# A change to a kernel

A Trainium2 kernel in raw Bass. Each change is traced through the code before it is run; then its result is given, and at the end why.

## The inputs

From the reference program:

~~~python
D_MODEL = 1024
BATCH = 1
SEQ = 256
DEPTH = 2
CHUNK = 64
N_A = DEPTH // 2
N_B = DEPTH - N_A
N_DENSE = (DEPTH + 1) // 2
N_MOE = DEPTH // 2
GMLP_CHUNK = 128
A_FFN = 6 * D_MODEL
A_HALF = A_FFN // 2
A_GROUPS = 8
A_GROUP_DIM = A_HALF // A_GROUPS
B_HEAD_DIM = 64
B_HEADS = D_MODEL // B_HEAD_DIM
Q_BLOCK = 128
D_FF = ((8 * D_MODEL // 3 + 255) // 256) * 256
N_EXPERTS = 8
TOP_K = 2
D_EXPERT = 7 * D_MODEL // 2
RMS_EPS = 1e-6
NEG_INF = -1e30
HEAD_DIM = 64
ROT_DIM = HEAD_DIM // 4
ROPE_THETA = 500000.0
DIL_GROUPS = ((128, 1), (512, 4), (2048, 16))
HEADS_PER_DIL_GROUP = 2
N_HEADS_A = len(DIL_GROUPS) * HEADS_PER_DIL_GROUP
N_HEADS_B = 6
N_HEADS_M = 4
MOBA_BLOCK = 256
MOBA_TOPK = 3
MOBA_Q_CHUNK = 32
N_MEM = 256
D_FF_2 = 4 * D_MODEL
N_BRANCH = 3
WIDTH_A = N_HEADS_A * HEAD_DIM
WIDTH_A_OUT = HEADS_PER_DIL_GROUP * HEAD_DIM
WIDTH_B = N_HEADS_B * HEAD_DIM
WIDTH_M = N_HEADS_M * HEAD_DIM
D_IN = 3 * WIDTH_A + 3 * WIDTH_B + WIDTH_M + N_BRANCH * D_MODEL
def setup_inputs(seed=0):
    out = dict(first_inputs(seed))
    for name, value in second_inputs(seed + 1).items():
        if name != "x":
            out[name + "_2"] = value
    return out
def setup_inputs(seed=0):
    import zlib
    import numpy as np
    out = dict(_drawn_inputs(seed))
    spreads = {}
    factors = {'a_v_norm_g': 3.173,
     'kv_norm_g': 8.0,
     'kv_b_f': 3.658,
     'k_norm_g': 3.925,
     'b_norm_g': 4.478,
     'q_norm_g': 8.0,
     'norm_mix_2': 3.945,
     'norm_mem_2': 8.0}
    for name, (base, spread) in spreads.items():
        noise = np.random.default_rng([zlib.crc32(name.encode()), seed]).standard_normal(out[name].shape)
        drawn = base * np.exp(spread * noise) if base else spread * noise
        out[name] = jnp.asarray(drawn.astype(out[name].dtype))
    for name, factor in factors.items():
        out[name] = (out[name] * factor).astype(out[name].dtype)
    return out
~~~

## The kernel

This version passes the check below. Parts that the changes do not touch are left out, as marked.

~~~python
import itertools
from contextlib import ExitStack
import concourse.bass as bass
from concourse import mybir
F32 = mybir.dt.float32
F32R = mybir.dt.float32r
BF16 = mybir.dt.bfloat16
I32 = mybir.dt.int32
U32 = mybir.dt.uint32
ALU = mybir.AluOpType
ACT = mybir.ActivationFunctionType
AX = mybir.AxisListType
P = 128
S = 256
NT = S // P
D = 1024
KC = D // P
BANK = 512
# ... lines 19 to 30 left out
NS = D_EXP // BANK
SLOTS = P
# ... lines 33 to 41 left out
UNIT = 2048
RING = 3
AHEAD = RING - 1
E_RAW = 7
# ... lines 46 to 101 left out
T_NUM, T_BANK, T_PREV = {}, {}, {}
def number_fills():
    last = [None, None]
    for where, keys in (("first", T_FIRST), ("layer", T_LAYER)):
        if where == "layer":
            last = [None, None]
        for n, k in enumerate(keys):
            bank = k[-1] % 2
            T_NUM[k] = n + (len(T_FIRST) if where == "layer" else 0)
            T_BANK[k] = bank
            T_PREV[k] = last[bank]
            last[bank] = k
# ... lines 114 to 125 left out
XRS = {k: n for n, k in enumerate(["O0", "Y0", "Y"])}
H_STAGE = {k: n for n, k in enumerate(["A", "F", "B", "X", "U"])}
N_STEP = N_EXP * NS
def expert_units():
    keys = []
    for g in range(N_STEP):
        keys += [("up", g, j) for j in range(4)]
        if g >= 1:
            keys += [("dn", g - 1, i) for i in range(2)]
    return keys + [("dn", N_STEP - 1, i) for i in range(2)]
EXPERT = expert_units()
N_EU = len(EXPERT)
EU = {k: n for n, k in enumerate(EXPERT)}
assert N_EU % RING == 0 and N_EU % E_RAW == 0
# ... lines 140 to 189 left out
def program(nc, x, mem, cst_d, masks_d, sml_d, gv_d, gm_d, gfin_d, a_w_spatial, kv_f, m_w_router, w_first, w_expert,
            w_layer, y_rows, out):
    ctx = ExitStack()
    with ctx:
        def sb(name, shape, dt=F32):
            return ctx.enter_context(nc.sbuf_tensor(name, shape, dt))
        def sem(name):
            return ctx.enter_context(nc.semaphore(name))
# ... lines 198 to 206 left out
        x_hi = sb("x_hi", [P, KC, S], F32R)
        x_lo = sb("x_lo", [P, KC, S], F32R)
        t_hi = sb("t_hi", [P, KC, S], F32R)
        t_lo = sb("t_lo", [P, KC, S], F32R)
# ... lines 211 to 213 left out
        qz, qzr = two_views("qz", [P, HEADS, S])
        kT, kTr = two_views("kT", [P, KC, S])
# ... lines 216 to 237 left out
        ones2 = cst[:, C_ONES:C_ONES + S]
# ... lines 239 to 261 left out
        comb = qzr[:, 4, :]
        ye_hi = qzr[:, 5:9, :].rearrange("p k n -> p (k n)")
        ye_lo = qzr[:, 9:13, :].rearrange("p k n -> p (k n)")
# ... lines 265 to 292 left out
        Y = ctx.enter_context(nc.psum_tensor("Y", [P, 4, BANK], F32))
        U = ctx.enter_context(nc.psum_tensor("U", [P, 2, BANK], F32))
        T = ctx.enter_context(nc.psum_tensor("T", [P, 2, BANK], F32))
        logit_bank = Y[:, 0:2, :].rearrange("p a n -> p (a n)")
# ... lines 297 to 299 left out
        def pair(n):
            return [U[:, t, :] for t in range(NT)] if n % 2 == 0 else [Y[:, t, :] for t in range(NT)]
        side = [Y[:, NT + t, :] for t in range(NT)]
        def branch_banks(br):
            return {0: [Y[:, 0, :], Y[:, 1, :]], 2: [U[:, 0, :], U[:, 1, :]], 1: [Y[:, 2, :], Y[:, 3, :]]}[br]
# ... lines 305 to 310 left out
        def gather_bank(m, f):
            if m == 0 and f >= 2:
                return T[:, 3 - f, :]
            return Y[:, 3 - f % 2, :]
# ... lines 315 to 426 left out
        e_loaded = [sem(f"e_loaded{i}") for i in range(E_RAW)]
        e_hi = sem("e_hi")
        e_lo = sem("e_lo")
        e_used = sem("e_used")
# ... lines 431 to 451 left out
        e_last_hi = sem("e_last_hi")
        e_last = sem("e_last")
        e_scat = sem("e_scat")
# ... lines 455 to 474 left out
        def unturned_banks(c):
            return [Y[:, 0:2, 0:S], Y[:, 2:4, 0:S]] if c == 1 else [U[:, 0:2, 0:S], T[:, 0:2, 0:S]]
# ... lines 477 to 493 left out
        def spatial_bank(j):
            return (T[:, 0, 0:A_GD], T[:, 1, 0:A_GD], Y[:, 2, 0:A_GD], Y[:, 3, 0:A_GD])[j % 4]
# ... lines 496 to 502 left out
        def turned_heads(name, g, half):
            bank = layer_bank(g) if name == "qT2" else T[:, T_BANK[name, g], :]
            return bank[half * HD:(half + 1) * HD, :].rearrange("p (k n) -> p k n", k=2)
# ... lines 506 to 542 left out
        def expert_slot(k):
            return k % RING
        def e_raw(k):
            i = k % E_RAW
            return slab(2 + i) if i < E_RAW - RING else raw[:, i - (E_RAW - RING), :]
        @block.sync
        def _(sp):
# ... lines 550 to 561 left out
            sp.sem_inc(e_lo, E_RAW)
            npass = sp.alloc_register("npass")
            with sp.Fori(0, npass) as ps:
                base = sp.snap(ps * N_EU)
                for k in range(N_EU):
                    if k == E_RAW - RING:
                        sp.wait_ge(lo_ready, N_FIRST)
                    sp.wait_ge(e_lo, base + (k + 1))
                    sp.dma_start(e_raw(k), w_expert[k]).then_inc(e_loaded[k % E_RAW], 16)
# ... lines 571 to 573 left out
            units = sp.snap(passes * N_EU + (E_RAW - RING + 1))
            for l in range(DEPTH):
                for u in range(N_FIRST, N_FIRST + N_LAYER):
                    if l == 0 and u < N_FIRST + RING:
                        sp.wait_ge(e_lo, units + (u - N_FIRST))
# ... lines 579 to 586 left out
            sp.dma_start(out[0, P:S, 0:BANK], xr[:, 1, 0:BANK]).then_inc(s_out, 16)
            sp.wait_ge(xr_ready, xr_no("O0") + DEPTH * 2 + 2)
            sp.dma_start(out[0, P:S, BANK:D], xr[:, 1, BANK:D]).then_inc(s_out, 16)
# ... lines 590 to 641 left out
        def _(act):
# ... lines 643 to 746 left out
            def split_o1(dest, g, l=None):
                act.wait_ge(o1_scaled, half_no(g, l))
                act.activation(dest[:, chunks_of(g, l), P:S], turned_rows(1, g, l), ACT.Copy).then_inc(o1_hi, 1)
# ... lines 750 to 778 left out
            for kc in range(KC):
# ... lines 780 to 783 left out
                act.activation(x_hi[:, kc, :], T[:, kc % 2, q // 2 * S:(q // 2 + 1) * S], ACT.Copy,
# ... lines 785 to 875 left out
            act.sem_inc(e_used, RING)
# ... lines 877 to 880 left out
            def output(e):
# ... lines 882 to 885 left out
                for n in range(2):
                    last = act.activation(y_sb[:, n * BANK:(n + 1) * BANK], Y[:, n, :], ACT.Copy)
# ... lines 888 to 892 left out
            with act.Fori(0, npass) as ps:
# ... lines 894 to 897 left out
                base = act.snap(ps * N_EU)
                ld = act.snap(ps * (N_EU // E_RAW * 16))
                step0 = act.snap(ps * N_STEP)
                k = 0
                def e_hi_next():
                    nonlocal k
                    s = expert_slot(k)
                    act.wait_ge(e_loaded[k % E_RAW], ld + (k // E_RAW + 1) * 16)
                    act.wait_ge(e_used, base + (k + 1))
# ... lines 907 to 919 left out
                for g in range(N_STEP):
                    e, s = g // NS, g % NS
                    if s == 1 and e >= 1:
                        e_ahead(EU["up", g, 0])
                        act.wait_ge(e_used, base + (EU["dn", g - 2, 1] + 1 + RING))
                        output(e)
                    if g == 0:
                        e_ahead(EU["up", 0, 1])
                        second_expert((3,))
                        e_ahead(EU["up", 0, 2])
                        act.wait_ge(e_used, base + RING)
                        output(0)
                        act.wait_ge(e_used, base + (EU["up", 0, 1] + 1 + RING))
                        act.activation(gu[:, 0, :], U[:, 0, :], ACT.Silu).then_inc(e_silu, 1)
                    if g == 1:
                        e_ahead(EU["up", 1, 1])
                        second_expert((2,))
                    e_ahead(EU["up", g, 3])
                    if g >= 1:
                        act.wait_ge(e_used, base + (EU["up", g, 3] + 1 + RING))
                        act.wait_ge(e_hid, step0 + g)
                        act.activation(gu[:, 0, :], U[:, 0, :], ACT.Silu).then_inc(e_silu, 1)
                        e_ahead(EU["dn", g - 1, 1] - (1 if g == N_STEP - 1 else 0))
# ... lines 943 to 956 left out
            act.wait_ge(e_used, passes * N_EU + 1)
# ... lines 958 to 960 left out
            act.activation(ye_hi[:, 0:BANK], Y[:, 0, :], ACT.Copy).then_inc(e_last_hi, 1)
            act.wait_ge(e_used, passes * N_EU + RING)
            act.activation(ye_hi[:, BANK:D], Y[:, 1, :], ACT.Copy).then_inc(e_last_hi, 1)
# ... lines 964 to 1024 left out
        def _(dve):
# ... lines 1026 to 1080 left out
            def split_o0(hi_d, lo_d, l=None):
                dve.wait_ge(o0_turned, 1 if l is None else l + 2)
                for g in range(2):
                    c = half_of(g, l)
                    dve.tensor_tensor(xr[:, 0, c], xr[:, 0, c], Y[:, g, 0:c.stop - c.start], ALU.mult).then_inc(o0_scaled, 1)
# ... lines 1086 to 1101 left out
            def split_o1(hi_d, lo_d, g, l=None):
                dve.wait_ge(o1_hi, half_no(g, l))
                k = chunks_of(g, l)
                dve.tensor_tensor(lo_d[:, k, P:S], turned_rows(1, g, l), hi_d[:, k, P:S].bitcast(F32),
# ... lines 1106 to 1133 left out
            def mlp_unturned(l):
# ... lines 1135 to 1139 left out
                for c in range(1, NU):
                    if c == 1:
                        ahead(("mu", 1, 0), l)
                        dve.wait_ge(m_row, l + 1)
                        dve.tensor_copy(rs_row, T[:, 1, 0:S]).then_inc(m_rsb, 1)
# ... lines 1145 to 1148 left out
                    for p in range(2):
# ... lines 1150 to 1155 left out
                        dve.scalar_tensor_tensor(gu[:, p, :].rearrange("p (b n) -> p b n", b=2), unturned_banks(c)[p], 0.0,
                                                 rs_row.unsqueeze(1).to_broadcast([P, 2, S]),
# ... lines 1158 to 1186 left out
            def add_tile(t):
                for n in range(2):
                    hs = h[:, t, n * BANK:(n + 1) * BANK]
                    last = dve.tensor_tensor(hs, hs, Y[:, 2 * t + n, :], ALU.add)
# ... lines 1191 to 1193 left out
            def softmax(items, beside, ready, finish, l=None):
                for i in range(-1, len(items)):
# ... lines 1196 to 1200 left out
                    if i + 1 < len(items):
# ... lines 1202 to 1205 left out
                        for bank in range(2 if n > 1 else 1):
                            j = slice(bank * per, min((bank + 1) * per, n)) if n > 1 else slice(0, 1)
# ... lines 1208 to 1227 left out
            for kc in range(KC):
                u, q = kc // 4, kc % 4
                dve.wait_ge(na_hi, kc + 1)
                dve.scalar_tensor_tensor(x_lo[:, kc, :], T[:, kc % 2, q // 2 * S:(q // 2 + 1) * S],
# ... lines 1232 to 1321 left out
            order(dve.tensor_copy(fe[0:HEADS, :], T[0:HEADS, 0, S:2 * S]))
            dve.tensor_tensor(fz[0:HEADS, :], T[0:HEADS, 0, 0:S], fe[0:HEADS, :], ALU.mult).then_inc(t_done, 1)
# ... lines 1324 to 1410 left out
            dve.memset(comb.bitcast(F32), 0.0).then_inc(e_comb, 1)
# ... lines 1412 to 1468 left out
            def add_gated(e, j, bank):
                hs = h[:, j // 2, j % 2 * BANK:(j % 2 + 1) * BANK]
                return dve.scalar_tensor_tensor(hs, bank, gates[:, j // 2, e:e + 1], hs, ALU.mult, ALU.add)
# ... lines 1472 to 1506 left out
            with dve.Fori(0, npass) as ps:
                back0 = dve.snap(ps * (16 * 2 * NT))
                y_step0 = dve.snap(ps * Y_STEPS)
                base = dve.snap(ps * N_EU)
# ... lines 1511 to 1513 left out
                def e_lo_next():
                    nonlocal k
                    s = expert_slot(k)
                    dve.wait_ge(e_hi, base + (k + 1))
                    dve.tensor_tensor(w_lo[:, s, :], e_raw(k), w_hi[:, s, :].bitcast(F32), ALU.subtract).then_inc(e_lo, 1)
# ... lines 1519 to 1530 left out
                for g in range(N_STEP):
                    e, s = g // NS, g % NS
                    if s == 1 and e >= 1:
                        e_ahead(EU["up", g, 0])
                    if s == 0 and e % 2 == 1 and e + 1 < N_EXP:
                        dispatch((e + 1) // 2)
                    if g == 0:
                        e_ahead(EU["up", 0, 2])
                        second_expert((3,))
                    if g == 1:
                        e_ahead(EU["up", 1, 1])
                        second_expert((2,))
                    e_ahead(EU["up", g, 3] - (1 if g < 2 else 0))
                    dve.wait_ge(e_silu, step0 + (g + 1))
                    if g == 0:
                        dve.wait_ge(e_used, base + (EU["up", 0, 3] + 1 + RING))
                    dve.tensor_tensor(pr[:, 0, :], gu[:, 0, :], U[:, 1, :], ALU.mult).then_inc(e_hid, 1)
                    if g >= 1:
                        e_ahead(EU["dn", g - 1, 1] - (1 if g == N_STEP - 1 else 0))
                    else:
                        e_ahead(EU["up", 0, 3])
# ... lines 1552 to 1564 left out
                    if (e, s) == (N_EXP - 1, turn_step):
                        dve.wait_ge(e_turn, ps + 1)
                        dve.tensor_copy(comb, Y[:, 2, 0:S]).then_inc(e_comb, 1)
# ... lines 1568 to 1579 left out
            for b in range(2):
                c = slice(b * BANK, (b + 1) * BANK)
                dve.wait_ge(e_last_hi, b + 1)
                dve.tensor_tensor(ye_lo[:, c], Y[:, b, :], ye_hi[:, c].bitcast(F32), ALU.subtract).then_inc(e_last, 1)
            for l in range(DEPTH):
# ... lines 1585 to 1591 left out
                def add_last(t):
                    if l > 0:
                        return add_tile(t)
                    dve.wait_ge(e_scat, t + 1)
                    add_gated(N_EXP - 1, 2 * t, Y[:, 2 * t, :])
                    dve.wait_ge(e_scat, t + 3)
                    return add_gated(N_EXP - 1, 2 * t + 1, Y[:, 2 * t + 1, :])
# ... lines 1599 to 1719 left out
            for n in range(2):
# ... lines 1721 to 1725 left out
                dve.tensor_tensor(h[:, 1, c], h[:, 1, c], Y[:, NT + n, :], ALU.add).then_inc(h_done, 1)
# ... lines 1727 to 1738 left out
        def _(pe):
# ... lines 1740 to 1796 left out
            def down_tile(key, t, a_hi, a_lo, first, final, between=None):
                s = unit_slot(UNITS[key])
                tok = slice(t * P, (t + 1) * P)
                for q in range(2):
                    if q == 1 and between is not None:
                        between()
                    for n in range(2):
                        w = slice(q * D + n * BANK, q * D + (n + 1) * BANK)
                        last = products(Y[:, 2 * t + n, :], a_hi[:, q, tok], a_lo[:, q, tok], w_hi[:, s, w], w_lo[:, s, w],
# ... lines 1806 to 1812 left out
            def down_by_columns(key, t, a_hi, a_lo):
                s = unit_slot(UNITS[key])
                tok = slice(t * P, (t + 1) * P)
                for n in range(2):
                    for q in range(2):
                        w = slice(q * D + n * BANK, q * D + (n + 1) * BANK)
                        last = products(Y[:, 2 * t + n, :], a_hi[:, q, tok], a_lo[:, q, tok], w_hi[:, s, w], w_lo[:, s, w],
# ... lines 1820 to 1823 left out
            def down_last_two(keys, parts, between, l=None, split=None):
                for t in range(NT):
                    for m, key in enumerate(keys):
# ... lines 1827 to 1836 left out
                        elif m == 1:
# ... lines 1838 to 1840 left out
            def out_moved(key, second, of_tile1, between, l=None):
                part = lambda i: (x_hi[:, 2 * i:2 * i + 2, :], x_lo[:, 2 * i:2 * i + 2, :])
                for t, i in ((0, 0), (0, 1), (1, 0), (1, 1)):
# ... lines 1844 to 1848 left out
                    elif (t, i) == (0, 1):
# ... lines 1850 to 1853 left out
                    elif t == 0:
# ... lines 1855 to 1867 left out
            def turn_rows(name, rows, l=None, groups=4, start=0):
                for g in range(start, groups):
                    bank = fill((name, g), l)
                    t, k0, tok = token_tile(g)
                    for i in range(4):
                        c = (k0 + i) * P
                        last = pe.transpose(bank[:, i * P:(i + 1) * P], rows[:, t, c:c + P], ident)
                    last.then_inc(t_filled, 3 if (name, g) == ("nKV", 3) else 1)
            def turn_hidden(key, chunks, l=None):
                pe.wait_ge(hid_ready, hid(key, l))
                for b in range(chunks // 2):
                    k = (*key, b) if chunks == 4 else key
                    bank = fill(k, l)
                    for i in range(2):
                        for t in range(NT):
                            c = (2 * b + i) * P
                            last = pe.transpose(bank[:, i * S + t * P:i * S + (t + 1) * P], pr[:, t, c:c + P], ident)
# ... lines 1885 to 1889 left out
            def up_unturned(c, l):
                for hf in range(2):
                    if (c, hf) == (1, 1):
                        pe.wait_ge(m_diag, l + 1)
                        pe.matmul(T[:, 1, 0:S], ones, rs_diag, start=True, stop=True).then_inc(m_row, 1)
                    s = unit_slot(UNITS["mu", c, hf])
                    pe.wait_ge(lo_ready, used(("mu", c, hf), l))
                    for b in range(4):
# ... lines 1898 to 1904 left out
                        bank = unturned_banks(c)[b // 2][:, b % 2, :]
                        for q in range(4):
                            kc = 4 * hf + q
                            w = slice(q * BANK + b * P, q * BANK + (b + 1) * P)
                            pe.matmul(bank, w_hi[:, s, w], x_hi[:, kc, :], start=kc == 0, stop=False)
                            pe.matmul(bank, w_hi[:, s, w], x_lo[:, kc, :], start=False, stop=False)
                            last = pe.matmul(bank, w_lo[:, s, w], x_hi[:, kc, :], start=False, stop=kc == KC - 1)
# ... lines 1912 to 1973 left out
            def spatial():
                for j in range(NT * A_GROUPS):
# ... lines 1976 to 1979 left out
                    elif j >= 4:
# ... lines 1981 to 1983 left out
            def turn_o0(chunks, l=None):
                pe.wait_ge(*((xr_ready, xr_no("O0")) if l is None else (o0_ready, l + 1)))
                for c in range(chunks):
                    last = turn_scale(Y[:, c // 4, c % 4 * P:(c % 4 + 1) * P], 0, c, l)
                last.then_inc(o0_turned, 1)
            def turn_scale(bank, t, c, l):
                rows = gate_t[:, t, :] if l is None else xr[:, 1, :]
                return pe.transpose(bank, rows[:, c * P:(c + 1) * P], ident)
# ... lines 1992 to 1996 left out
            def softmax(items, value, beside, l=None):
                def logits(i):
# ... lines 1999 to 2017 left out
                    for n, head, kp, kt, v, mask, forget in tiles:
# ... lines 2019 to 2025 left out
                        elif halves:
# ... lines 2027 to 2069 left out
            def keep_warm(n, bank=U[:, 0, :]):
                for i in range(n):
                    pe.matmul(bank, t_lo[:, 6, 0:P], t_lo[:, 4:6, :].rearrange("p k n -> p (k n)"), start=True, stop=True)
            def turn_x(groups):
                for g in groups:
                    bank = fill(("nA", g))
                    for i in range(2):
                        for t in range(NT):
# ... lines 2078 to 2082 left out
                            last = pe.transpose(bank[:, i * S + t * P:i * S + (t + 1) * P], h[:, t, c:c + P], ident)
# ... lines 2084 to 2089 left out
            for c in range(NA):
# ... lines 2091 to 2105 left out
                if c == 2:
                    pe.wait_ge(s_wsp, 16)
                    for i in range(2):
                        bank = fill(("wsT", i))
                        for q in range(4):
                            last = pe.transpose(bank[:, q * P:(q + 1) * P], ws[:, 4 * i + q, :], ident)
# ... lines 2112 to 2115 left out
            def forget_rows():
                pe.wait_ge(f_wf, 1)
                bank = fill(("fT", 0))
                for kc in range(KC):
                    w_f = [wf2[:, kc, n * HEADS:(n + 1) * HEADS] for n in range(2)]
                    for n, (w, part) in enumerate(((w_f[0], x_hi), (w_f[0], x_lo), (w_f[1], x_hi))):
                        last = pe.matmul(bank[0:HEADS, 0:S], w, part[:, kc, :],
# ... lines 2123 to 2125 left out
                for t in range(NT):
                    last = pe.matmul(bank[0:HEADS, S + t * P:S + (t + 1) * P], ones[:, 0:HEADS], diag[:, t, :], start=True, stop=True)
                last.then_inc(t_filled, 1)
            def turn_heads(name, rows, groups):
                for g in groups:
                    before = odd_no(name, g) - 2
                    if before > 0:
                        pe.wait_ge(odd_done, before)
                    bank = fill((name, g))
                    for i in range(2):
                        for t in range(NT):
                            c = (2 * g + i) * P
                            last = pe.transpose(bank[:, i * S + t * P:i * S + (t + 1) * P], rows[:, t, c:c + P], ident)
                    last.then_inc(t_filled, 1)
            for n in range(4):
                if n == 0:
                    up_moved(QKVG[0], pair(0), "nKV", h, h_tile("F"))
                else:
                    if n == 2:
                        pe.wait_ge(t_done, filled(("nB", 1)))
                        forget_rows()
                    if n >= 2:
                        pe.wait_ge(proj_out, proj(QKVG[n]) - 2)
                    for hf in range(2):
                        up_unit(QKVG[n], hf, pair(n), *((x_hi, x_lo) if QKVG[n][0] == "kv" else (t_hi, t_lo)))
                        if n == 1 and hf == 0:
                            turn_rows("nB", h, groups=2)
                        if n == 3 and hf == 0:
                            pe.wait_ge(v_ready, NT + 1)
                            turn_heads("kT", k_t, range(2))
            turn_heads("kT", k_t, range(2, 4))
            for hf in range(2):
                beside_unit(("kv", 2), hf, True, x_hi, x_lo)
            pe.wait_ge(proj_out, proj(("bi", 1)))
            up_unit(("kv", 3), 0, pair(0), x_hi, x_lo)
            pe.wait_ge(v_ready, NT + 2)
            turn_heads("qT", q_t, range(2))
            pe.wait_ge(lo_ready, used(("kv", 3, 1)))
            up_tile(("kv", 3), 1, 0, pair(0), x_hi, x_lo)
            turn_heads("qT", q_t, range(2, 4))
            up_tile(("kv", 3), 1, 1, pair(0), x_hi, x_lo).then_inc(unit_used, 1)
            pe.wait_ge(t_done, filled(("qT", 3)))
            pe.wait_ge(odd_done, odd_no("qT", 3))
            pe.wait_ge(s_ncum, 32)
            pe.wait_ge(s_zero, 1)
            pe.wait_ge(s_bf, 2)
            def beside1(i):
                for n in BESIDE1[i + 1]:
                    u, t = n // NT, n % NT
                    beside_half(("bi", 2 + u // 2), u % 2, t, t_hi, t_lo, signal=bi_tile0 if n == 6 else None)
            softmax(ITEMS1, lambda tile: v_t[:, tile[2], tile[3][1] * HD:(tile[3][1] + 1) * HD], beside1)
            pe.wait_ge(o0_done, half_no(1))
            out_moved("bo", lambda: turn_o1(1), lambda g: pe.wait_ge(o1_done, g + 1), lambda: turn_first("nM", h, h_tile("B")))
            pe.wait_ge(r_wr, 1)
            for t in range(NT):
                if t == 1:
                    h_tile("B")(1)
                    turn_rows("nM", h, start=2)
                    keep_warm(7, Y[:, 2, :])
                pe.wait_ge(t_done, filled(("nM", 2 * t + 1)))
                for n, part in enumerate((x_hi, x_lo)):
                    for kc in range(KC):
                        last = pe.matmul(U[:, t, 0:2 * N_EXP], part[:, kc, t * P:(t + 1) * P], wr2[:, kc, :],
                                         start=n == 0 and kc == 0, stop=n == 1 and kc == KC - 1)
            last.then_inc(r_logits, 1)
            keep_warm(9, Y[:, 2, :])
            pe.wait_ge(r_chosen, 1)
            pe.matmul(U[:, 0, 16:16 + N_EXP], tri, chosen[:, 0, :], start=True, stop=True)
            pe.matmul(U[:, 1, 16:16 + N_EXP], ones, chosen[:, 0, :], start=True, stop=False)
            pe.matmul(U[:, 1, 16:16 + N_EXP], tri, chosen[:, 1, :], start=False, stop=True)
            pe.matmul(U[:, 0, 32:32 + N_EXP], ones, chosen[:, 0, :], start=True, stop=False)
            pe.matmul(U[:, 0, 32:32 + N_EXP], ones, chosen[:, 1, :], start=False, stop=True).then_inc(r_place, 1)
            keep_warm(6, Y[:, 2, :])
            pe.wait_ge(xr_rounded, NT)
            pe.wait_ge(xr_split, 1)
            def gather(m, f):
                for i in range(2):
                    bank = gather_bank(m, f)[:, i * 2 * SLOTS:(i + 1) * 2 * SLOTS]
                    c = slice((2 * f + i) * P, (2 * f + i + 1) * P)
                    for t in range(NT):
                        pe.matmul(bank, xr_hi[:, t, c], disp[m % 2][:, t, :], start=t == 0, stop=False)
                        if (m, f, i, t) == (0, 0, 0, 1):
                            keep_warm(2, U[:, 1, :])
# ... lines 2209 to 2219 stand in the diff
                n0 = pe.snap(ps * N_EXP)
                base = pe.snap(ps * N_EU)
                step0 = pe.snap(ps * N_STEP)
                gath0 = pe.snap(ps * (4 * N_EXP))
                pe.wait_ge(e_disp, disp0 + 1)
                pe.wait_ge(e_comb, ps + 1)
                for f in range(4):
                    gather(0, f)
                def e_up(g):
                    if g >= 1:
                        pe.wait_ge(e_hid, step0 + g)
                    if g % NS == 0 and g > 0:
                        pe.wait_ge(e_glo, gath0 + expert_tokens_no(g // NS))
                    g_hi, g_lo = gathered(g // NS)
                    for j in range(4):
                        k = EU["up", g, j]
                        r = expert_slot(k)
                        pe.wait_ge(e_lo, base + (k + 1 + E_RAW))
                        for q in range(4):
                            if g == 0 and j < 2 and q in (0, 2):
                                pe.wait_ge(e_glo, gath0 + (2 * j + q // 2 + 1))
                            kc = 4 * (j % 2) + q
                            w = slice(q * BANK, (q + 1) * BANK)
                            last = products(U[:, j // 2, :], g_hi[:, kc, :], g_lo[:, kc, :], w_hi[:, r, w], w_lo[:, r, w],
                                            kc == 0, kc == KC - 1)
                        last.then_inc(e_used, 1)
                def e_down(g, units):
                    e, s = g // NS, g % NS
                    if s == 0 and 0 in units:
                        pe.wait_ge(e_yhi, n0 + (e + 1))
                    pe.wait_ge(e_tlo, step0 + (g + 1))
                    for i in units:
                        k = EU["dn", g, i]
                        r = expert_slot(k)
                        pe.wait_ge(e_lo, base + (k + 1 + E_RAW))
                        for q in range(2):
                            c = 4 * (g % 2) + 2 * i + q
                            for n in range(2):
                                w = slice(q * D + n * BANK, q * D + (n + 1) * BANK)
                                last = products(Y[:, n, :], t_hi[:, c, 0:SLOTS], t_lo[:, c, 0:SLOTS], w_hi[:, r, w], w_lo[:, r, w],
                                                s == 0 and i == 0 and q == 0, s == NS - 1 and i == 1 and q == 1)
                        last.then_inc(e_used, 1)
# ... lines 2262 to 2280 stand in the diff
                    if g >= 1:
                        e_down(g - 1, (0,))
                    if (e, s) == (N_EXP - 1, turn_step):
                        for t in range(NT):
                            c = slice(e % 2 * SLOTS, (e % 2 + 1) * SLOTS)
                            last = pe.transpose(Y[:, 2, t * P:(t + 1) * P], disp[e // 2 % 2][:, t, c].bitcast(F32), ident)
                        last.then_inc(e_turn, 1)
                    for f in FILLS[s] if e % 2 == 1 and e + 1 < N_EXP else ():
                        m = (e + 1) // 2
                        if f == 0:
                            pe.wait_ge(e_disp, disp0 + (m + 1))
                        elif f >= 2:
                            pe.wait_ge(e_glo, gath0 + gathered_no(m, f - 2, 1))
                        gather(m, f)
                    if g < 2:
                        pe.wait_ge(e_glo, gath0 + gathered_no(0, 3 - g, 1))
                    pe.wait_ge(e_hid, step0 + (g + 1))
                    for q in range(4):
                        last = pe.transpose(T[:, g % 2, q * P:(q + 1) * P], pr[:, 0, q * P:(q + 1) * P], ident)
                    last.then_inc(e_tf, 1)
                    if g >= 1:
                        e_down(g - 1, (1,))
                e_down_last()
                pe.wait_ge(r_done, 1)
                pe.reg_load(npass, npass_i[0:1, 0:1])
            passes = pe.value_load(npass_i[0:1, 0:1], min_val=1, max_val=2)
# ... lines 2307 to 2315 stand in the diff
                    turn_first("nX", h, h_tile("X", l), l)
                    keep_warm(6)
                for c in range(NQ):
                    if c == 0:
                        up_moved(("in", 0), pair(0), "nX", h, h_tile("X", l), l)
                    else:
                        project(("in", c), c, x_hi, x_lo, l)
                    if c in (1, 2):
                        pe.wait_ge(s_mem, l * 16 + 16)
                        turn_rows("nMem", memr, l, groups=2 * c, start=2 * c - 2)
                pe.wait_ge(t_done, filled(("nMem", 3), l))
                project(("mk", 0), NQ, t_hi, t_lo, l)
                def gates(b):
                    key, hf = gate_unit(b)
                    beside_unit(key, hf, b == 0, x_hi, x_lo, l)
                def gates_half(n):
                    key, hf = gate_unit(n // NT)
                    beside_half(key, hf, n % NT, x_hi, x_lo, l)
                def beside2(i):
                    for n in BESIDE2[i + 1]:
                        gates_half(n)
                gates(0)
                pe.wait_ge(v_ready, l + (NT + 3))
                pe.wait_ge(proj_out, proj(("mk", 0), l))
                a0, b0, m0 = 0, 3 * W_A, 3 * W_A + 3 * W_B
                q_at = [(qkv, a0 + i * P) for i in range(3)] + [(qkv, b0 + i * P) for i in range(3)] + [(qkv, m0 + i * P) for i in range(2)]
                k_at = [(qkv, a0 + W_A + i * P) for i in range(3)] + [(qkv, b0 + W_B + i * P) for i in range(3)] + [(km, i * P) for i in range(2)]
                for name, cols in (("qT2", q_at), ("kT2", k_at)):
                    for g in range(4):
                        if name == "kT2":
                            pe.wait_ge(t_done, filled(("qT2", g), l))
                            pe.wait_ge(odd_done, odd_no("qT2", g, l))
                        elif g < 2:
                            fill((name, g), l)
                        bank = layer_bank(g)
                        for i in range(2):
                            rows, c = cols[2 * g + i]
                            for t in range(NT):
                                last = pe.transpose(bank[:, i * S + t * P:i * S + (t + 1) * P], rows[:, t, c:c + P], ident)
                        last.then_inc(t_filled, 1)
                    gates(1 if name == "qT2" else 2)
                pe.wait_ge(t_done, filled(("kT2", 3), l))
                def value(tile, both=False):
                    which, head = tile[3]
                    if both:
                        c = a0 + 2 * W_A + head // 2 * P
                        return qkv[:, tile[2], c:c + P]
                    rows, c = {"a": (qkv, a0 + 2 * W_A), "b": (qkv, b0 + 2 * W_B), "m": (km, W_M)}[which]
                    return rows[:, tile[2], c + head * HD:c + (head + 1) * HD]
                softmax(ITEMS2, value, beside2, l)
                gates_half(2 * (2 * NG) - 2)
                gates_half(2 * (2 * NG) - 1)
                y_rows = lambda t, l=l: pe.wait_ge(xr_ready, xr_no(("Y0", "Y")[t], l))
                def branch_part(kc, t):
                    u, q = ("pj", kc // 2), kc % 2
                    br = BRANCH[kc]
                    s = unit_slot(UNITS[u])
                    tok = slice(t * P, (t + 1) * P)
                    first, last_part = BRANCH.index(br) == kc, kc + 1 == KB or BRANCH[kc + 1] != br
                    if t == 0 and q == 0:
                        pe.wait_ge(lo_ready, used(u, l))
                    if t == 1 and first:
                        pe.wait_ge(branch, pj_no(br, 0, l))
                    for n in range(2):
                        w = slice(q * D + n * BANK, q * D + (n + 1) * BANK)
                        last = products(branch_banks(br)[n], t_hi[:, kc, tok], t_lo[:, kc, tok], w_hi[:, s, w], w_lo[:, s, w],
                                        first, last_part)
                    if t == 1 and q == 1:
                        last.then_inc(unit_used, 1)
                    elif last_part:
                        last.then_inc(pj_sums, 1)
                pe.wait_ge(o0_done, half_no(1, l))
                for kc in range(KB):
                    if kc == 1:
                        pe.wait_ge(o1_scale, half_no(1, l))
                    if kc == 3:
                        pe.wait_ge(proj_out, proj(("in", NQ + GATES[-1]), l))
                    branch_part(kc, 0)
                pe.wait_ge(o1_done, half_no(1, l))
                for kc in range(KB):
# ... lines 2396 to 2407 left out
def constants(np):
# ... lines 2409 to 2414 left out
    c[:, C_ONES:C_ONES + S] = 1.0
# ... lines 2416 to 2419 left out
    angle = np.arange(S, dtype=np.float32)[:, None] * inv_freq[None, :]
# ... lines 2421 to 2424 left out
def laid_out(np, a):
# ... lines 2426 to 2439 left out
    for e in range(N_EXP):
        up = cols(a["m_w_in"][0, e]).reshape(2, NS, 2, P, UNIT)
        dn = rows(a["m_w_out"][0, e]).reshape(NS, 2, P, UNIT)
        for k, (kind, g, i) in enumerate(EXPERT):
            if g // NS == e:
                expert[k] = up[i // 2, g % NS, i % 2] if kind == "up" else dn[g % NS, i]
# ... lines 2446 to 2453 left out
def kernel(**inputs):
# ... lines 2455 to 2481 left out
    out = nc.dram_tensor("out", (1, S, D), F32, kind="ExternalOutput").ap()
# ... lines 2483 to 2485 left out
~~~

## The check

Each version is built for the chip and then run in the instruction-level simulator with its race detector on. The run must end, and the outputs must be finite and agree with the reference within bounds. A version can fail by a data race, a semaphore race, a deadlock, NaN or inf, wrong values, a read of memory that it has not written, or a refusal by the build. The simulator fills memory that was never written with NaN and refuses most reads of bytes that still belong to an earlier tile.

## Change 1, to the kernel above

~~~diff
--- before.py
+++ after.py
@@ -2209,11 +2209,15 @@
                             pe.wait_ge(xr_split, NT)
                         last = pe.matmul(bank, xr_lo[:, t, c], disp[m % 2][:, t, :], start=False, stop=t == NT - 1)
                 last.then_inc(e_gath, 1)
-            def put_back(j, bank):
-                t, n = j // 2, j % 2
+            def put_back(n):
                 c = slice(n * BANK, (n + 1) * BANK)
-                pe.matmul(bank, comb[:, t * P:(t + 1) * P], ye_hi[:, c], start=True, stop=False)
-                pe.matmul(bank, comb[:, t * P:(t + 1) * P], ye_lo[:, c], start=False, stop=True).then_inc(e_scat, 1)
+                pe.wait_ge(e_last_hi, n + 1)
+                for t in range(NT):
+                    pe.matmul(Y[:, 2 * t + n, :], comb[:, t * P:(t + 1) * P], ye_hi[:, c], start=True, stop=False)
+                pe.wait_ge(e_last, n + 1)
+                for t in range(NT):
+                    pe.matmul(Y[:, 2 * t + n, :], comb[:, t * P:(t + 1) * P], ye_lo[:, c], start=False, stop=True)\
+                        .then_inc(e_scat, 1)
             npass = pe.alloc_register("npass")
             with pe.Fori(0, npass) as ps:
                 disp0 = pe.snap(ps * (N_EXP // 2))
@@ -2262,19 +2266,21 @@
                 def e_down_last():
                     g = N_STEP - 1
                     pe.wait_ge(e_tlo, step0 + N_STEP)
-                    for i in range(2):
-                        k = EU["dn", g, i]
-                        r = expert_slot(k)
-                        pe.wait_ge(e_lo, base + (k + 1 + E_RAW))
-                        for n in range(2):
+                    for n in range(2):
+                        for i in range(2):
+                            k = EU["dn", g, i]
+                            r = expert_slot(k)
+                            if n == 0:
+                                pe.wait_ge(e_lo, base + (k + 1 + E_RAW))
                             for q in range(2):
                                 c = 4 * (g % 2) + 2 * i + q
                                 w = slice(q * D + n * BANK, q * D + (n + 1) * BANK)
                                 last = products(Y[:, n, :], t_hi[:, c, 0:SLOTS], t_lo[:, c, 0:SLOTS], w_hi[:, r, w], w_lo[:, r, w],
                                                 False, i == 1 and q == 1)
-                            if (i, n) == (1, 0):
+                            if n == 1:
+                                last.then_inc(e_used, 1)
+                            elif i == 1:
                                 last.then_inc(e_half, 1)
-                        last.then_inc(e_used, 1)
                 for g in range(N_STEP):
                     e, s = g // NS, g % NS
                     e_up(g)
@@ -2307,9 +2313,7 @@
             pe.wait_ge(e_comb, passes + 1)
             pe.wait_ge(e_glo, passes * (4 * N_EXP))
             for n in range(2):
-                pe.wait_ge(e_last, n + 1)
-                for t in range(NT):
-                    put_back(2 * t + n, Y[:, 2 * t + n, :])
+                put_back(n)
                 keep_warm(1 + n)
             for l in range(DEPTH):
                 if l == 0:
~~~

### Trace

1. Hunks in order.
 - Hunk 1: `put_back(j, bank)` becomes `put_back(n)`. It waits `e_last_hi >= n + 1`, issues the two `ye_hi` products into `Y[:, n, :]` and `Y[:, 2 + n, :]`, waits `e_last >= n + 1`, issues the two `ye_lo` products, and increments `e_scat` on each.
 - Hunk 2: `e_down_last` makes `n` the outer loop and `i` the inner one. It touches banks Y0 and Y1, two weight slots, `e_lo`, `e_used` and `e_half`.
 - Hunk 3: the caller loses `pe.wait_ge(e_last, n + 1)` and its `t` loop, and calls `put_back(n)`.

2. Hunk 2, counts. Trips (n,i) run (0,0), (0,1), (1,0), (1,1). Both `e_lo` waits come in the n=0 trips: `base + (N_EU-2) + 1 + 7` and `base + (N_EU-1) + 1 + 7`. `e_half` rises once, at (0,1). `e_used` rises at (1,0) and (1,1). The old code gave one `e_half` and two `e_used` as well, so per-pass totals agree. All these increments come from PE matmuls, which complete in program order by the Trainium skill's "TensorE: Matmul & The Clock Gate".

3. Do the increments still mean what their waiters need? `e_half` fires after Y0 has received (0,q0), (0,q1), (1,q0), (1,q1), so Y0 is complete. The first `e_used` fires after dn(last,0) has served both n=0 and n=1, so its slot is free. The second fires after dn(last,1) has served both, so Y1 is complete too. ACT's `e_used >= passes * N_EU + RING` before reading `Y[:, 1, :]` equals all units used, because `act.sem_inc(e_used, RING)` seeds 3. That read stays ordered.

4. Could moving dn(last,0)'s release later cause a deadlock? PE now needs dn(last,1) before releasing dn(last,0). ACT makes unit k = N_EU-1 after `e_used >= base + N_EU`, which is 3 + used, so used must be N_EU-3. That covers units through index N_EU-4, which is `("dn", N_STEP-2, 0)`. It was released by `e_down(g - 1, (0,))` earlier. With RING = 3, the slots of N_EU-2 and N_EU-1 differ. The raw load needs `e_lo >= base + k + 1`, which concerns unit k-7. No printed wait on the path needs dn(last,0) used, so no cycle appears. Lines 943 to 956 and 1552 to 1564 are left out and are not guessed at.

5. Accumulation in the reordered loop: `start` is False throughout and `stop` comes only at i == 1 and q == 1. Y0 and Y1 are separate banks, and within each the order of addends is the old one. `w` and `c` keep their formulas. The values are unchanged.

6. Pass boundary: in pass 1, ACT makes unit 0 of the second pass after `e_used >= N_EU + 1`, that is used N_EU-2, and this is reached before `e_down_last`. Later units wait for the (1,0) and (1,1) increments, which PE reaches without needing them. This closes.

7. Hunk 1, n = 0. The producers are, on ACT, `act.activation(ye_hi[:, 0:BANK], Y[:, 0, :], ACT.Copy).then_inc(e_last_hi, 1)`, and on DVE, `dve.wait_ge(e_last_hi, b + 1)` followed by `dve.tensor_tensor(ye_lo[:, c], Y[:, b, :], ye_hi[:, c].bitcast(F32), ALU.subtract).then_inc(e_last, 1)`. So `e_last_hi = 1` says that ye_hi columns 0 to 511 are written and that ACT has finished reading Y0. It says nothing of DVE.

8. PE at n = 0: `pe.wait_ge(e_last_hi, 1)`, then t=0 writes `Y[:, 0, :]` with `start=True` from `comb[:, 0:128]` and `ye_hi[:, 0:512]`, and t=1 writes `Y[:, 2, :]`. Does anything order the t=0 write behind DVE's read of `Y[:, 0, :]`? Both engines are released by the same value, `e_last_hi >= 1`. The DVE read signals only through `e_last`, and PE waits on `e_last` after the two `start=True` products. The removed line `pe.wait_ge(e_last, n + 1)`, which stood before them, was the ordering.

9. Could an earlier PE wait stand in? `pe.wait_ge(e_comb, passes + 1)` is met by the memset of `comb` plus one `tensor_copy(comb, ...)` per pass inside the loop, all before the DVE tail. `pe.wait_ge(e_glo, passes * (4 * N_EXP))` by its name and count concerns the gathers of the passes. Neither can cover an instruction issued later on DVE, which must itself wait for `e_last_hi`. The pair is unordered.

10. Consequences at n = 0: DVE reads 512 fp32 columns of Y0 on 128 partitions while PE writes the same bank and quadrants. The Trainium skill's PSUM page says that a TensorE write together with a VectorE read on one bank × quadrant raises `PSUM_COLLISION`, with no arbitration. If the PE write comes first, ye_lo becomes the scattered product minus ye_hi, which is wrong data; that is a secondary effect of the same overlap.

11. n = 1 repeats it: `e_last_hi >= 2` comes from the ACT copy of Y1, then PE writes `Y[:, 1, :]` with `start=True` while DVE at b = 1 reads `Y[:, 1, :]`. `keep_warm(1)` in between writes U0 and waits on nothing. The t=1 targets, banks 2 and 3, are not read by the DVE split, so the exposure is banks 0 and 1.

12. Remaining points of the hunk. The `ye_lo` products follow `e_last`, so their operand is written. The `e_scat` order is n0t0, n0t1, n1t0, n1t1, giving 1 to 4. `add_last(0)` waits 1 and 3 for banks 0 and 1, and `add_last(1)` waits 2 and 4 for banks 2 and 3. All match. Two groups open at once stand in different banks, so `start=True` of one does not clear the other. Operands are the same kinds as before.

13. Weighing: the reordered `e_down_last` closes on its counts. `put_back` does not, since PE overwrites Y0 and Y1 after a signal that covers only ACT's read, while DVE's read of the same bank is released by that same signal. This holds on every schedule, as no path orders the pair. It is met in the first `put_back(0)`, ahead of any value comparison. The forecast is a data race on PSUM bank Y0.

Verdict before the run: it fails with a data race (chance of passing: 3 in 100).

### Result

The version failed with a data race.

~~~text
PsumBankConflict: PSUM bank conflict (core 0): PE WRITE(Y) and the earlier DVE READ(Y) both use PSUM bank 0, partitions 0-31, and nothing orders them: the earlier instruction is DVE instruction #931 and engine PE is only synchronized with DVE instructions through #929.
Prior Instruction I-8604 : DVE TensorTensor wait:S[e_last_hi]>=1 out=[dt.float32r@qz_r_set+2304:[[4096, 128], [1, 512]]] in=[dt.float32@Y_set:[[2048, 128], [1, 512]], dt.float32@qz_r_set+1280:[[4096, 128], [1, 512]]] op=AluOpType.subtract  update:S[e_last]++1
Current Instruction I-18371 :  PE Matmult wait:S[e_last_hi]>=1 out=[dt.float32@Y_set:[[2048, 128], [1, 512]]] in=[dt.float32r@qz_r_set+1280:[[4096, 128], [1, 512]], dt.float32r@qz_r_set+1024:[[4096, 128], [1, 128]]] start_tensor_calc=True stop_tensor_calc=False tile_size=(128, 128) tile_position=(0, 0) 
~~~

## Trying a fix

Steps 8 and 10 found this fault: I-8604, DVE #931, is the b = 0 subtract reading Y bank 0, and I-18371 is PE's t = 0 product, both waiting for e_last_hi >= 1; PE is synchronized only through #929. Step 11 names the bank 1 repeat.

~~~diff
--- before.py
+++ after.py
@@ -2213,7 +2213,8 @@
                 c = slice(n * BANK, (n + 1) * BANK)
                 pe.wait_ge(e_last_hi, n + 1)
-                for t in range(NT):
+                for t in (1, 0):
+                    if t == 0:
+                        pe.wait_ge(e_last, n + 1)
                     pe.matmul(Y[:, 2 * t + n, :], comb[:, t * P:(t + 1) * P], ye_hi[:, c], start=True, stop=False)
-                pe.wait_ge(e_last, n + 1)
                 for t in range(NT):
                     pe.matmul(Y[:, 2 * t + n, :], comb[:, t * P:(t + 1) * P], ye_lo[:, c], start=False, stop=True)\
~~~

The t = 1 product still starts on e_last_hi, but writes bank 2 + n, which the DVE split does not read. The t = 0 write follows e_last for both n, and so do both ye_lo products. The e_scat order is unchanged. The new risk is an earlier reader of banks 2 or 3 that only e_last covered; e_comb and e_glo likely cover those readers, so a pass is likely. Chance of passing: 90 in 100.

The patched version passed the check.

The check passed, which confirms that the DVE reads of banks 0 and 1 now precede PE's writes; the patched version was not run on a chip. The patch cures the fault. It gives up the early `ye_hi` product at t = 0 and keeps the one at t = 1. That `e_comb` and `e_glo` cover earlier readers of banks 2 and 3 is partly a guess at left-out lines. Another mend would write the t = 0 products to a different bank and change `add_last` to read it there, if a bank is free.

## Why change 1 failed

The rule comes from the Trainium skill's PSUM page: two engines may not touch one bank × quadrant unordered, so a write must be ordered after every earlier read of that bank × quadrant by another engine. Before the change, the caller's `pe.wait_ge(e_last, n + 1)` before both products protected these lines.

A chip would be exposed too (not run): the page states that a TensorE write overlapping a VectorE read raises `PSUM_COLLISION` and that colliding reads mostly get wrong data.

The trace in hindsight. The forecast was right. Steps 7 and 8 decided it. Step 9 correctly rules out `e_comb`, which counts one memset plus one copy per pass; its account of `e_glo` rests on the name and count, since the increments are left out, and the message confirms the conclusion. Step 11 extends the fault to `Y[:, 1, :]`; that is sound by the code, though the message names only bank 0, and the patched version orders both. Step 4 left lines 943 to 956 and 1552 to 1564 unseen; the patched version keeps the reordered `e_down_last` and passed as a whole, so that doubt did not show as a deadlock in the simulator.

To carry over. When a consumer's wait moves from the last reader's semaphore to an earlier engine's, list every engine that still reads the PSUM bank being overwritten. A TensorE write there, whatever its `start` flag, must be ordered after each of those reads in the same bank × quadrant, for example by a wait on that engine's semaphore or through a chain of other waits. As far as other engines' use of the bank goes, a write to a bank × quadrant may go early once their earlier reads and writes there are already covered.
